# A change to a kernel

A Trainium2 kernel in raw Bass. Each change is traced through the code before it is run; then its result is given, and at the end why.

## The inputs

From the reference program:

~~~python
D_MODEL = 2048
BATCH = 1
SEQ = 256
DEPTH = 1
N_META = 16
BLOCK = 128
PAD = BLOCK - N_META
MIX_W = D_MODEL
GROUP_W = MIX_W // 4
SSM_W = GROUP_W
SSM_H = 16
SSM_G = SSM_W // SSM_H
SSM_P = 64
ML_HEADS = 4
ML_DH = GROUP_W // ML_HEADS
ML_CONV = 4
FX_HEADS = 4
FX_DH = GROUP_W // FX_HEADS
POOL_WINDOWS = (2, 4, 8, 16)
POOL_GW = GROUP_W // len(POOL_WINDOWS)
D_FF = 4 * D_MODEL
EPS = 1e-6
NEG = -1e30
IN_SPLIT = (SSM_W, GROUP_W, GROUP_W, GROUP_W, GROUP_W, ML_HEADS, ML_HEADS, GROUP_W, GROUP_W, GROUP_W, FX_HEADS, GROUP_W)
IN_COLS = sum(IN_SPLIT)
F32 = jnp.float32
_first_inputs = first_inputs
_narrow_inputs = first_inputs
DEPTH_2 = 2
MLA_HEADS = 8
MLA_NOPE_DIM = 128
MLA_ROPE_DIM = 64
MLA_V_DIM = 128
Q_LORA_RANK = 512
KV_LORA_RANK = 256
MLA_WIDTH = MLA_HEADS * MLA_V_DIM
RET_HEADS = 8
RET_QK_DIM = 128
RET_V_DIM = 128
RET_WIDTH = RET_HEADS * RET_V_DIM
RET_CHUNK = 128
MIX_WIDTH = MLA_WIDTH + RET_WIDTH
D_FF_2 = 4 * D_MODEL
Q_BLOCK = 128
def setup_inputs(seed=0):
    out = dict(first_inputs(seed))
    for name, value in second_inputs(seed + 1).items():
        if name != "x":
            out[name + "_2"] = value
    return out
def setup_inputs(seed=0):
    import zlib
    import numpy as np
    out = dict(_drawn_inputs(seed))
    spreads = {}
    factors = {'attn_norm_2': 8.0,
     'q_norm_2': 8.0,
     'kv_norm_2': 8.0,
     'w_uq_2': 4.157,
     'beta_attn_2': 64.0,
     'beta_ret_2': 8.0,
     'mlp_norm_2': 8.0,
     'final_norm_2': 7.726}
    for name, (base, spread) in spreads.items():
        noise = np.random.default_rng([zlib.crc32(name.encode()), seed]).standard_normal(out[name].shape)
        drawn = base * np.exp(spread * noise) if base else spread * noise
        out[name] = __import__('jax').numpy.asarray(drawn.astype(out[name].dtype))
    for name, factor in factors.items():
        out[name] = (out[name] * factor).astype(out[name].dtype)
    return out
~~~

## The kernel

This version passes the check below. Parts that the changes do not touch are left out, as marked.

~~~python
import math
from contextlib import ExitStack
import numpy as np
import concourse.bass as bass
from concourse import mybir
F32 = mybir.dt.float32
F32R = mybir.dt.float32r
I32 = mybir.dt.int32
ALU = mybir.AluOpType
ACT = mybir.ActivationFunctionType
AX = mybir.AxisListType
P = 128
D = 2048
KD = D // P
CHUNKS = D // 512
SEQ = 256
RT = SEQ // P
META = 16
L = META + SEQ
FF = 4 * D
EPS = 1e-6
# ... lines 22 to 28 left out
DH = 128
TAPS = 4
SSM_G, SSM_H, SSM_P = 32, 16, 64
ST = SSM_G * SSM_P // P
# ... lines 33 to 37 left out
W_IN2 = 4928
C_Q, C_KV, C_KR, C_RQ, C_RK, C_RV, C_RG = 0, 512, 768, 832, 1856, 2880, 3904
HEADS2 = 8
DN, DR = 128, 64
# ... lines 42 to 45 left out
V_PRE_MIX, V_PRE_FFN, V_LAM_RE, V_LAM_IM, V_LOG_DT, V_D, V_GLU_B, V_CONV, V_ML_G, V_POOL = (
    0, 16, 32, 48, 64, 80, 84, 92, 124, 128)
V_LAYER, V_PER_LAYER = 132, 54
V_ATTN, V_QN, V_KVN, V_BETA, V_MLP = 0, 16, 20, 22, 38
# ... lines 50 to 53 left out
def constants():
# ... lines 55 to 63 left out
    parts = dict(
        ident=np.eye(P),
        eps=np.full((P, 1), EPS),
# ... lines 67 to 73 left out
    at, place = 0, {}
# ... lines 75 to 78 left out
NORM = dict(ss=1, rsr=1, tr=8, trhi=8, xt=8)
STAGES = dict(
    first_norm=dict(ss=1, rsr=1, xn=2, tr=KD, trhi=KD, xt=KD), w_in1=dict(quad=10, tile=18, evA=36),
    w_out=dict(quad=5, half=1), post=dict(sq=RT, ssum=RT, ss=RT, mo0=CHUNKS, resid0=CHUNKS, resid=CHUNKS),
    pre_ffn=NORM, up=dict(quad=16, tile=48, uph=64, upd=64), down=dict(quad=16, sth=64, stl=64, half=1),
    col=dict(col=1), pre_attn=NORM, w_in2a=dict(quad=4, evA=4, evD=4, half=1),
# ... lines 85 to 92 stand in the diff
             5: (COL_MQ, T_MQ), 6: (COL_MQ + 512, T_MK), 7: (COL_PU, T_PU), 8: (COL_MQ + 1024, T_MV),
             9: (COL_MQ + 1536, T_MO)}
LAST = 9
def tiles_before(q):
    return 0 if q == 0 else 4 * (q - 1)
MIX_PANELS = [("mix", 0), ("glu", 0), ("glu", 1), ("mix", 1), ("glu", 2), ("glu", 3)] + [("mix", i) for i in range(2, 16)]
MIX_ORDER = (4, 5, 6, 7, 0, 1, 2, 3)
def mix_bank(r, n):
    return 4 * (n // 2) + 2 * r + n % 2
# ... lines 102 to 107 stand in the diff
class Steps:
    def __init__(self):
        self.n = {k: 0 for stage in STAGES.values() for k in stage}
        self.per_layer = {k: sum(STAGES[s].get(k, 0) for s in LAYER) for k in self.n}
        self.layer = None
    def stage(self, name):
        at = {}
        for k, steps in STAGES[name].items():
            n = self.n[k]
            at[k] = n if self.layer is None else self.layer * self.per_layer[k] + n
            self.n[k] = n + steps
        return at
    def peek(self, name):
        n = dict(self.n)
        at = self.stage(name)
        self.n = n
        return at
# ... lines 125 to 131 left out
def build(nc, A, out, place, n_const):
    with ExitStack() as ctx:
# ... lines 134 to 136 left out
        whi = sb("whi", [P, 2, 2048], F32R)
        wlo = sb("wlo", [P, 2, 2048], F32R)
        xT_at = -(-nc.sbuf_base // 32) * 32
        xT1 = sb("xT", [P, KD, 2, L], F32R)
        xT = xT1[:, :, :, :].rearrange("p k s t -> p (k s t)")[:, 0:KD * 2 * SEQ].rearrange(
            "p (k n) -> p k n", k=KD)
        under = nc.alloc_sbuf_tensor_at("under_xT", [P, KD * 2 * L], F32, offset=xT_at)
        stage_at = -(-nc.sbuf_base // 32) * 32
        stage = sb("stage", [P, 4, 2 * SEQ], F32R)
# ... lines 146 to 148 left out
        small = sb("small", [P, 2048])
        cst = sb("cst", [P, n_const])
        cols = sb("cols", [P, V_ALL])
        lcol = sb("lcol", [P, V_PER_LAYER])
        ss = sb("ss", [P, 24])
        ss_parts = ss[:, 16:24]
        rs = sb("rs", [P, 16])
        R_ATTN, R_Q, R_KV, R_MLA, R_FFN, R_POST = 0, 2, 4, 6, 8, 10
        ps = ctx.enter_context(nc.psum_tensor("ps", [P, 8, 512], F32))
        def const(name, rows=P):
            at, n = place[name]
            return cst[0:rows, at:at + n]
        ident = const("ident")
        eps = const("eps")
        select = const("select", HEADS1).rearrange("p (h n) -> p h n", h=HEADS1)
        def carve(mem, at, *shape):
            n = int(np.prod(shape))
            v = mem[:, at:at + n]
            if len(shape) == 2:
                return v.rearrange("p (a b) -> p a b", a=shape[0])
            if len(shape) == 3:
                return v.rearrange("p (a b c) -> p a b c", a=shape[0], b=shape[1])
            return v
        hT = carve(big, 0, FF // P, SEQ)
        pT = carve(big, 0, 36, L)
        WORK = 36 * L
# ... lines 175 to 179 left out
        zb = carve(big, WORK + 1024, 2, ST, 32)
# ... lines 181 to 203 left out
        FINE, COARSE = 16, L // 16
# ... lines 205 to 214 left out
        proj = carve(big, 0, RT, W_IN2)
        qn = carve(big, RT * W_IN2, RT, HEADS2, DN + DR)
        HW = RT * W_IN2 + RT * 1536
        qkT = carve(big, HW, 2, 512)
        soft = carve(big, HW + 1024, 2, 384)
        prob = carve(big, HW + 1792, 2, 384)
        probT = carve(big, HW + 2560, 2, 384)
        kv = carve(under, 4608, RT, HEADS2, 256)
        qrT = carve(small, 0, 2, SEQ)
        krT = carve(small, 512, SEQ)
# ... lines 225 to 230 stand in the diff
        pos_f = sb("pos_f", [P, RT])
        tq1, tq2 = carve(small, 1408, 8, 32), carve(small, 1664, 8, 32)
        up_lo = sb("up_lo", [P, 2, SEQ])
# ... lines 234 to 236 left out
        names = ["raw0", "raw1", "raw2", "raw3", "rawg0", "rawg1", "rawg2", "rawg3",
                 "ar", "bct", "bt", "bu", "bur", "col", "cols", "cpy", "ct", "cv1", "cv2", "dS", "em", "evA",
                 "evD", "evT", "fe", "fin", "fl", "fmix", "fn", "fp", "fsc", "ft", "fv", "fx", "g1", "g2",
                 "g3", "g4", "g5", "gel", "gn", "gsh", "gst", "hi", "hn", "ld_cst", "ld_dt", "dtr", "ld_gain", "ld_gb",
# ... lines 241 to 248 stand in the diff
            return ps[0:rows, bank, at:at + n]
        @block.sync
        def _(sp):
            st = Steps()
            def quad(Q, src, view, first=False):
                for u in range(4):
                    if not first:
                        sp.wait_ge(sig["lo"], 4 * Q + u - 3)
                    sp.dma_start(view(raw[:, u, :]), src(u)).then_inc(sig[f"raw{u}"], 16)
            def plain(width):
                return lambda slot: slot[:, 0:width]
            def tiled(k, width):
                return lambda slot: slot[:, 0:k * width].rearrange("p (k n) -> p k n", k=k)
# ... lines 262 to 265 left out
            def square(w, rows0, c0):
                return w[rows0:rows0 + 512, c0].rearrange("(k p) n -> p k n", p=P)
# ... lines 268 to 337 left out
            with sp.Fori(0, DEPTH2) as layer:
# ... lines 339 to 349 left out
                quad(st.stage("w_uq")["quad"], lambda u: w[u * P:u * P + P, :], plain(1536))
                w = of("w_ukv_2")
                quad(st.stage("w_ukv")["quad"], lambda u: w[(u % 2) * P:(u % 2) * P + P,
# ... lines 353 to 361 stand in the diff
                    st.stage(name)
                st.leave()
            for i in range(2 * RT):
                r, c = i // 2, slice(i % 2 * (D // 2), i % 2 * (D // 2) + D // 2)
                sp.wait_ge(sig["fin"], i + 1)
                sp.dma_start(out[0, r * P:(r + 1) * P, c], mo[:, r, c]).then_inc(sig["st_out"], 16)
            sp.wait_ge(sig["st_out"], 16 * 2 * RT)
        @block.tensor
        def _(pe):
            st = Steps()
            mm, tr = pe.matmul, pe.transpose
            def panel_rows(s, chunks, x_of, start, stop, at=0, bank_of=lambda r, n: 4 * r + n, free=None, half=False):
                for r in range(RT):
                    for part, w in ((0, whi), (0, wlo), (1, whi)):
                        for n, (c0, width) in enumerate(chunks):
                            bank = bank_of(r, n)
# ... lines 378 to 384 left out
            def xT_of(k):
                return lambda part, r: xT[:, k, part * SEQ + r * P:part * SEQ + (r + 1) * P]
            def need_panel(Q, u):
                pe.wait_ge(sig["lo"], 4 * Q + u + 1)
            def rows(name, ready=None, free=None, first=0, x_of=xT_of):
                at = st.stage(name)
                chunks = [(n * 512, 512) for n in range(4)]
                for k in range(KD):
                    need_panel(at["quad"], k)
                    if ready:
                        ready(k)
                    panel_rows(k % 2, chunks, x_of((first + k) % KD), k == 0, k == KD - 1, free=free if k == 0 else None,
                               half="half" in at and k == KD - 1).then_inc(sig["pan"], 1)
            def tile_banks(at, tile, ready):
                for b in range(KD // 2):
                    ready(b)
                    for j in range(2):
                        for r in range(RT):
                            last = tr(psum(b, P, at=SEQ * j + P * r), tile(2 * b + j, r), ident)
                    last.then_inc(sig["tr"], 1)
            def norm(name, resid):
                at = st.stage(name)
                tile_banks(at, lambda k, r: x[:, r, k * P:(k + 1) * P],
                           lambda b: pe.wait_ge(sig["resid"], resid["resid"] + b // 2 + 1))
                return at
            def tiles_left(at):
                return lambda r, n: pe.wait_ge(sig["xt"], at["xt"] + 4 * r + n + 1)
# ... lines 412 to 727 left out
            with pe.Fori(0, DEPTH2) as layer:
# ... lines 729 to 764 left out
                for k in range(4):
                    need_panel(at["quad"], k)
                    panel_rows(k % 2, [(0, 512), (512, 512), (1024, 512)],
                               lambda part, r: stage[:, k, part * SEQ + r * P:part * SEQ + (r + 1) * P],
                               k == 0, k == 3, bank_of=lambda r, n: Q_BANKS[r][n],
                               free=left_by_c if k == 0 else None, half=k == 3).then_inc(sig["pan"], 1)
                evq, at = at, st.stage("w_ukv")
                pe.wait_ge(sig["xt"], lora["xt"] + 3)
                def left_by_q(half):
                    def wait(r, n):
                        bank = 4 * r + 2 * half + n
# ... lines 776 to 778 left out
                for u in range(4):
                    half, k = divmod(u, 2)
                    need_panel(at["quad"], u)
                    panel_rows(u % 2, [(0, 512), (512, 512)], xT_of(k), k == 0, k == 1,
# ... lines 783 to 789 stand in the diff
                        pe.wait_ge(sig["evA"], evk["evA"] + 2)
                    if i == 8:
                        pe.wait_ge(sig["rope"], rope["rope"] + 2)
                    if i >= 2:
                        pe.wait_ge(sig["evT"], at["evT"] + (i if i >= 8 else i - 1))
# ... lines 795 to 810 left out
                def head_scores(i):
# ... lines 812 to 814 left out
                    if i >= 2:
                        pe.wait_ge(sig["dS"], at["dS"] + i - 1)
                    t = qkT[:, i % 2, :]
                    bank = 2 + i % 2
                    if i < 8:
                        mm(psum(bank, SEQ), t[:, SEQ:SEQ + P], t[:, 0:SEQ], start=True, stop=True)
                        last = mm(psum(bank, P, at=SEQ), t[:, SEQ + P:2 * SEQ], t[:, P:SEQ], start=True, stop=True)
                    else:
# ... lines 823 to 841 stand in the diff
                        v = [proj[:, r, C_RV + h * P:C_RV + (h + 1) * P] for r in range(RT)]
                    else:
# ... lines 844 to 856 stand in the diff
                    if 1 <= step < 17:
                        head_scores(step - 1)
                    if 2 <= step < 10:
                        head_values(step - 2)
                    if 11 <= step < 19:
# ... lines 862 to 877 stand in the diff
        @block.scalar
        def _(act):
            st = Steps()
            fn = act.activation
            def split(Q, u, width, used=True):
                act.wait_ge(sig[f"raw{u}"], 16 * (Q + 1))
                if used:
                    act.wait_ge(sig["pan"], 4 * Q + u - 1)
                act.copy(whi[:, u % 2, 0:width], raw[:, u, 0:width]).then_inc(sig["hi"], 1)
            def quad(Q, width, then={}, begun=0):
                for u in range(4):
                    if u >= begun:
                        split(Q, u, width)
                    if u + 1 in then:
                        then[u + 1]()
# ... lines 893 to 902 left out
            def norm_hi(at, gains, first=0, banks=range(KD // 2)):
                for b in banks:
                    act.wait_ge(sig["tr"], at["tr"] + b + 1)
                    for j in range(2):
                        k = (first + 2 * b + j) % KD
                        last = fn(xT[:, k, 0:SEQ], psum(b, SEQ, at=SEQ * j), ACT.Copy, scale=gains[:, k:k + 1])
                    last.then_inc(sig["trhi"], 1)
            def norm(name, gains, at_big, col):
                at = st.stage(name)
                def square(r):
                    fn(big[:, at_big + r * D:at_big + (r + 1) * D], x[:, r, :], ACT.Square,
                       accum_out=ss[:, col + r:col + r + 1])
                def scales():
                    square(1)
                    act.drain()
                    fn(rs[:, col:col + RT], ss[:, col:col + RT], ACT.Sqrt, scale=1.0 / D, bias=eps).then_inc(sig["ss"], 1)
                return at, square, {1: lambda: norm_hi(at, gains, banks=FIRST_BANKS),
                            2: lambda: (norm_hi(at, gains, banks=LAST_BANKS), square(0)), 3: scales}
# ... lines 921 to 924 left out
                Q, t0, u0 = at["quad"], at["tile"], at["upd"]
# ... lines 926 to 940 left out
            def down(last_tiles):
                at = st.stage("down")
                def four(i, between=None):
                    for u in range(4):
                        split(at["quad"] + i, u, D)
                        act.copy(stage[:, u, 0:SEQ], hT[:, bass.ds(i * 4 + u, 1), :].rearrange("p o n -> p (o n)"))\
                            .then_inc(sig["sth"], 1)
                        if u == 0 and between:
                            between()
                four(0, last_tiles)
                with act.Fori(1, STAGES["down"]["quad"]) as i:
                    four(i)
                return at
# ... lines 954 to 1181 left out
            with act.Fori(0, DEPTH2) as layer:
# ... lines 1183 to 1267 left out
                def decays(i):
                    if i >= 2:
                        act.wait_ge(sig["dS"], at["dS"] + i - 1)
                    fn(decay[:, i % 2, :], const("rel"), ACT.Exp, scale=LOG_GAMMA[i]).then_inc(sig["wr"], 1)
                def softmax(i):
                    m = i - 8
                    act.wait_ge(sig["nb"], at["nb"] + m + 1)
                    if m >= 2:
                        act.wait_ge(sig["xp"], at["xp"] + m - 1)
                    for r, (c0, c1) in enumerate(((0, P), (P, 384))):
# ... lines 1278 to 1324 stand in the diff
            fn(big[:, 4096:6144], x[:, 0, :], ACT.Square, accum_out=ss[:, 0:1])
            act.wait_ge(sig["resid"], st.n["resid"])
            fn(big[:, 6144:8192], x[:, 1, :], ACT.Square, accum_out=ss[:, 1:2])
            act.drain()
            fn(rs[:, 0:RT], ss[:, 0:RT], ACT.Sqrt, scale=1.0 / D, bias=eps).then_inc(sig["ss"], 1)
        @block.vector
        def _(dve):
            st = Steps()
            tt, ts, stt, copy = dve.tensor_tensor, dve.tensor_scalar, dve.scalar_tensor_tensor, dve.tensor_copy
            MUL, ADD, SUB = ALU.mult, ALU.add, ALU.subtract
            def split(Q, u, width):
                dve.wait_ge(sig["hi"], 4 * Q + u + 1)
                tt(wlo[:, u % 2, 0:width], raw[:, u, 0:width], whi[:, u % 2, 0:width].bitcast(F32), SUB).then_inc(sig["lo"], 1)
            def quad(Q, width, then={}, begun=0):
                for u in range(4):
                    if u >= begun:
                        split(Q, u, width)
                    if u + 1 in then:
                        then[u + 1]()
# ... lines 1344 to 1353 left out
            def norm_lo(at, gains, first=0, banks=range(KD // 2)):
                for b in banks:
                    dve.wait_ge(sig["trhi"], at["trhi"] + b + 1)
                    for j in range(2):
                        k = (first + 2 * b + j) % KD
                        last = stt(xT[:, k, SEQ:2 * SEQ], psum(b, SEQ, at=SEQ * j), gains[:, k:k + 1],
                                   xT[:, k, 0:SEQ].bitcast(F32), MUL, SUB)
                    last.then_inc(sig["xt"], 1)
# ... lines 1362 to 1414 left out
            def add_to_x(name, at, pan, scale=None):
                st.stage(name)
                for r in range(RT):
                    complete(r, at, pan)
                    for n in range(CHUNKS):
                        c = slice(n * 512, (n + 1) * 512)
                        if scale:
                            last = stt(x[:, r, c], psum(4 * r + n), scale(r), x[:, r, c], MUL, ADD)
                        else:
                            last = tt(x[:, r, c], x[:, r, c], psum(4 * r + n), ADD)
                        if r:
                            last.then_inc(sig["resid"], 1)
# ... lines 1427 to 1801 left out
            with dve.Fori(0, DEPTH2) as layer:
# ... lines 1803 to 1846 left out
                def q_rows():
                    dve.wait_ge(sig["pan"], 4 * q["quad"] + 4)
                    flat = qn[:, 1, :, :].rearrange("p h n -> p (h n)")
                    for bank in Q_LEAVE[1]:
                        n = Q_BANKS[1].index(bank)
                        ts(flat[:, n * 512:(n + 1) * 512], psum(bank), rs[:, R_Q + 1:R_Q + 2], None, MUL).then_inc(sig["evD"], 1)
                k = st.stage("w_ukv")
                quad(k["quad"], 1024, {1: q_rows})
                for half in range(2):
                    dve.wait_ge(sig["pan"], 4 * k["quad"] + 2 * half + 2)
                    for n in range(2):
                        ts(kv[:, 1, 4 * half + 2 * n:4 * half + 2 * n + 2, :].rearrange("p h n -> p (h n)"),
# ... lines 1859 to 1865 stand in the diff
                    bank = 2 + i % 2
                    s_ = soft[:, i % 2, :]
                    if i >= 2:
                        if i < 10:
                            dve.wait_ge(sig["vv"], at["vv"] + i - 1)
                        else:
                            dve.wait_ge(sig["pr"], at["pr"] + m - 1)
# ... lines 1873 to 1876 left out
                    else:
# ... lines 1878 to 1882 left out
                        ts(hl[:, m, 0:RT], hl[:, m, 6:6 + RT], -MLA_SCALE, None, MUL).then_inc(sig["nb"], 1)
                def weights(i):
                    m = i - 8
                    dve.wait_ge(sig["xp"], at["xp"] + m + 1)
# ... lines 1887 to 1916 stand in the diff
            dve.wait_ge(sig["ss"], st.n["ss"] + 1)
            dve.reciprocal(rs[:, 0:RT], rs[:, 0:RT])
            dve.wait_ge(sig["ld_gain"], 48)
            dve.drain()
            for r in range(RT):
                for c in (slice(0, D // 2), slice(D // 2, D)):
                    stt(mo[:, r, c], x[:, r, c], rs[:, r:r + 1], gain[:, c], MUL, MUL).then_inc(sig["fin"], 1)
        @block.gpsimd
        def _(pool):
            st = Steps()
            tt, ts = pool.tensor_tensor, pool.tensor_scalar
            MUL, ADD, SUB = ALU.mult, ALU.add, ALU.subtract
            with nc.allow_non_contiguous_dma(reason="vectors and small blocks"):
                first = P + 1
                pool.dma_start(cst[:, 0:first], A["constants"][:, 0:first]).then_inc(sig["ld_cst"], 16)
                for c, part in enumerate(("re", "im")):
                    b = A[f"ssm_b_{part}"].rearrange("o g p h -> (o g p) h").rearrange("(j q) h -> q j h", q=P)
                    pool.dma_start(load_b[:, c, :, :], b).then_inc(sig["ld_ssm"], 16)
                    cc = A[f"ssm_c_{part}"].rearrange("o g h p -> (o g h) p").rearrange("(a q) p -> q a p", q=P)
# ... lines 1936 to 2024 left out
                def add_first(at):
                    for n in range(CHUNKS):
                        pool.wait_ge(sig["mo0"], at["mo0"] + n + 1)
                        c = slice(n * 512, (n + 1) * 512)
                        tt(x[:, 0, c], x[:, 0, c], mo[:, 0, c], ADD).then_inc(sig["resid0"], 1)
# ... lines 2030 to 2033 left out
                add_first(at)
                pool.wait_ge(sig["resid"], CHUNKS)
# ... lines 2036 to 2041 stand in the diff
                    tt(t2, x2, sin, MUL)
                    pool.drain()
# ... lines 2044 to 2051 left out
                with pool.Fori(0, DEPTH2) as layer:
# ... lines 2053 to 2055 left out
                    first_panels("w_in2a")
                    b = st.stage("w_in2b")
                    for name in ("w_in2c", "lora_norm"):
# ... lines 2059 to 2065 stand in the diff
                    for r in range(RT):
                        rotate(proj[:, r, C_RQ:C_RV].rearrange("p (h n) -> p h n", h=16), 64,
                               wide(rcos, r, 16, 32, 64), wide(rsin, r, 16, 32, 64), t1, t2)
                        last = rotate(proj[:, r, C_KR:C_RQ].rearrange("p (h n) -> p h n", h=1), 32,
                                      wide(rcos, r, 1, 0, 32), wide(rsin, r, 1, 0, 32), t1[:, 0:1, 0:32], t2[:, 0:1, 0:32])
                    last.then_inc(sig["rope"], 1)
                    pool.wait_ge(sig["evA"], q["evA"] + 3)
                    pool.wait_ge(sig["evD"], q["evD"] + 3)
# ... lines 2074 to 2113 stand in the diff
                    for name in ("down", "add_ffn"):
                        st.stage(name)
                    st.leave()
                pool.wait_ge(sig["resid"], CHUNKS * (2 + 2 * DEPTH2 - 1))
# ... lines 2118 to 2122 left out
    for part in (PI_A, PI_B, PI_C):
# ... lines 2124 to 2145 left out
~~~

## The check

Each version is built for the chip and then run in the instruction-level simulator with its race detector on. The run must end, and the outputs must be finite and agree with the reference within bounds. A version can fail by a data race, a semaphore race, a deadlock, NaN or inf, wrong values, a read of memory that it has not written, or a refusal by the build. The simulator fills memory that was never written with NaN and refuses most reads of bytes that still belong to an earlier tile. The race detector takes semaphore waits and drains, with what follows from them, as order. Queue order serves between TensorE's matmuls and transposes, except in the row-tile case below; on another engine it does not order a compute instruction's write after an earlier compute instruction's read, whatever the distance. It also counts as data races, when nothing orders them, two engines on one PSUM bank and 32-partition quadrant, reads included; two matmuls from different row tiles of one tiling mode into one bank and quadrant; and two Pool instructions in which different Q7 cores both read or both write the same 16 partitions, the cores being counted from each operand's start partition. A wait on an engine's compute instruction covers its earlier compute instructions. Most reads of SBUF or PSUM bytes last written under another tensor's name are refused, padding included.

## Change 1, to the kernel above

~~~diff
--- before.py
+++ after.py
@@ -85,8 +85,9 @@
     w_in2b=dict(quad=4, evA=4, evD=4, half=1), w_in2c=dict(quad=2, evA=2, evD=2, half=1),
     lora_norm=dict(ss=1, rsr=1, tr=3, trhi=3, xt=3), w_uq=dict(quad=1, evA=3, evD=3, half=1),
     w_ukv=dict(quad=1, evA=4, evD=4), rope=dict(rope=2),
-    heads=dict(tT=16, evT=16, sc=16, wr=8, dS=16, nb=8, pr=8, xp=8, pt=8, vv=16, oo=16),
-    mixed=dict(gn=1, gsq=1, grc=1, ret=1, msum=1, mx=1, mla=1, tr=8, trhi=8, xt=8), w_o=dict(quad=4, half=1),
+    heads=dict(tT=16, evT=16, sc=16, wr=8, dS=16, nb=8, pr=8, xp=8, pt=8, vv=16, oo=8, om=8,
+               gn=1, gsq=1, grc=1, ret=4, rtr=4, rhi=4, rlo=4),
+    mixed=dict(mx=1, mla=1, tr=4, trhi=4, xt=4), w_o=dict(quad=4),
     add_o=dict(resid=CHUNKS), add_ffn=dict(resid=CHUNKS))
 U_STAGE, GATE_STAGE = 0, 1
 PROJECTED = {0: (COL_U, T_U), 2: (COL_FQ, T_FQ), 3: (COL_FQ + 512, T_FK), 4: (COL_FQ + 1024, T_FV),
@@ -102,6 +103,12 @@
 LAYER = ("col", "pre_attn", "w_in2a", "w_in2b", "w_in2c", "lora_norm", "w_uq", "w_ukv", "rope",
          "heads", "mixed", "w_o", "add_o", "pre_ffn", "up", "down", "add_ffn")
 FIRST_BANKS, LAST_BANKS = range(0, 4), range(4, 8)
+W_O_PANELS = [(0, "ret", 0), (0, "ret", 1), (1, "ret", 0), (1, "ret", 1),
+              (0, "mla", 0), (0, "mla", 1), (1, "mla", 0), (1, "mla", 1)]
+W_O_PANELS += [(c, kind, half) for c in (2, 3) for kind in ("mla", "ret") for half in (0, 1)]
+W_O_TILE = dict(ret=0, mla=HEADS2)
+def values_bank(i):
+    return 6 if i == 14 else 7
 LATENT_BANKS = (2, 3, 7)
 Q_BANKS = ((2, 3, 0), (6, 4, 5))
 Q_LEAVE = ((0, 2, 3), (4, 5, 6))
@@ -225,6 +232,8 @@
         decay = carve(small, 768, 2, SEQ)
         hl = sb("hl", [P, 8, 8])
         gstat = carve(small, 1344, 4, 16)
+        moments = carve(small, 1920, 16, 2)
+        stats6 = carve(small, 1952, RT, 6)
         rope_cs = sb("rope_cs", [P, 4 * 96])
         rcos, rsin = [carve(rope_cs, RT * 96 * i, RT, 96) for i in range(2)]
         top_row = carve(rope_cs, 0, L)
@@ -241,8 +250,8 @@
                  "ld_pos", "ld_pw", "ld_rows", "ld_ssm", "ld_x", "ld_xm", "ld_xr", "lo", "mix", "mlx", "msc", "g3f", "fxs", "fxl", "pxs", "pxl", "sxs", "sxl", "mxs", "mxl",
                  "msq", "mst", "mtr", "mx", "nb", "nh", "nv", "oo", "pan", "pl", "pm", "pr", "prm_a", "prm_b",
                  "pt", "pw", "resid", "rope", "rot", "rota", "sc", "sg", "sm", "ss", "st_out", "sth", "stl",
-                 "tT", "tr", "trhi", "upd", "uph", "vev", "vtr", "vv", "wm", "wr", "xn", "xp",
-                 "xt", "gsq", "grc", "ret", "msum", "mla", "half", "rsr", "tile", "sq", "ssum", "yps", "yst", "yt", "prm_c", "s5rot", "yev", "ld_x1", "ld_cst2", "evG", "ld_rows2", "zeros", "cpy2", "rawh0", "rawh1", "rawh2", "rawh3", "xmn", "mo0", "resid0", "zb", "zs"]
+                 "tT", "tr", "trhi", "upd", "uph", "vev", "vtr", "vv", "om", "rtr", "rhi", "rlo", "wm", "wr", "xn", "xp",
+                 "xt", "gsq", "grc", "ret", "mla", "half", "rsr", "tile", "sq", "ssum", "yps", "yst", "yt", "prm_c", "s5rot", "yev", "ld_x1", "ld_cst2", "evG", "ld_rows2", "zeros", "cpy2", "rawh0", "rawh1", "rawh2", "rawh3", "xmn", "mo0", "resid0", "zb", "zs"]
         sig = {n: ctx.enter_context(nc.semaphore(n)) for n in names}
         block = ctx.enter_context(nc.Block())
         def psum(bank, n=512, rows=P, at=0):
@@ -353,9 +362,12 @@
                                                      (u // 2) * 1024:(u // 2) * 1024 + 1024], plain(1024))
                 w = of("w_o_2")
                 Q = st.stage("w_o")["quad"]
-                for part, rows0 in ((0, HEADS2 * P), (1, 0)):
-                    with sp.Fori(0, 2) as i:
-                        quad(Q + 2 * part + i, lambda u: w[bass.ds(i * 512 + rows0 + u * P, P), :], plain(D))
+                with sp.Fori(0, 2) as i:
+                    quad(Q + i, lambda u: w[bass.ds(HEADS2 * P - i * HEADS2 * P + u % 2 * 512, 512),
+                                            u // 2 * 512:u // 2 * 512 + 512].rearrange("(k p) n -> p k n", p=P), tiled(4, 512))
+                with sp.Fori(0, 2) as i:
+                    quad(Q + 2 + i, lambda u: square(w, u * 512, bass.ds(1024 + i * 512, 512)),
+                         tiled(4, 512))
                 mlp(of("w_up_2"), of("w_down_2"))
                 for name in ("col", "pre_attn", "lora_norm", "rope", "heads", "mixed", "add_o", "pre_ffn",
                              "add_ffn"):
@@ -783,7 +795,7 @@
                                bank_of=lambda r, n: 4 * r + 2 * half + n,
                                free=left_by_q(half) if k == 0 else None).then_inc(sig["pan"], 1)
                 evk, rope = at, st.stage("rope")
-                at = st.stage("heads")
+                heads = at = st.stage("heads")
                 def head_transposes(i):
                     if i == 0:
                         pe.wait_ge(sig["rope"], rope["rope"] + 1)
@@ -823,19 +835,19 @@
                         for r, c0 in ((0, 0), (1, P)):
                             keys = (r + 1) * P
                             mm(psum(bank, keys, at=c0), t[:, r * P:(r + 1) * P], t[:, SEQ:SEQ + keys], start=True, stop=False)
-                            last = mm(psum(bank, keys, at=c0), qrT[0:DR, i % 2, r * P:(r + 1) * P], krT[0:DR, 0:keys],
+                            last = mm(psum(bank, keys, at=c0), qrT[:, i % 2, r * P:(r + 1) * P], krT[:, 0:keys],
                                       start=False, stop=True)
                     last.then_inc(sig["sc"], 1)
                 def prob_transposes(i):
                     m = i - 8
                     pe.wait_ge(sig["pr"], at["pr"] + m + 1)
-                    if m >= 2:
-                        pe.wait_ge(sig["pt"], at["pt"] + m - 1)
+                    if m:
+                        pe.wait_ge(sig["pt"], at["pt"] + m)
                     for b in range(3):
-                        last = tr(psum(4 + i % 2, P, at=b * P), prob[:, i % 2, b * P:(b + 1) * P], ident)
+                        last = tr(psum(4, P, at=b * P), prob[:, i % 2, b * P:(b + 1) * P], ident)
                     last.then_inc(sig["xp"], 1)
                 def head_values(i):
-                    h = i % 8
+                    h, bank = i % 8, values_bank(i)
                     if i < 8:
                         pe.wait_ge(sig["dS"], at["dS"] + i + 1)
                         p = soft[:, i % 2, :]
@@ -844,13 +856,45 @@
                         pe.wait_ge(sig["pt"], at["pt"] + i - 8 + 1)
                         p = probT[:, i % 2, :]
                         v = [kv[:, r, h, DN:2 * DN] for r in range(RT)]
-                    if i:
+                    if i == 0:
+                        pe.wait_ge(sig["evD"], evk["evD"] + 4)
+                    elif i <= 8:
                         pe.wait_ge(sig["oo"], at["oo"] + i)
                     else:
-                        pe.wait_ge(sig["evD"], evk["evD"] + 4)
-                    mm(psum(7, P), p[:, 0:P], v[0], start=True, stop=True)
-                    mm(psum(7, P, at=P), p[:, P:SEQ], v[0], start=True, stop=False)
-                    mm(psum(7, P, at=P), p[:, SEQ:384], v[1], start=False, stop=True).then_inc(sig["vv"], 1)
+                        pe.wait_ge(sig["om"], at["om"] + min(i - 8, 6))
+                    mm(psum(bank, P), p[:, 0:P], v[0], start=True, stop=True)
+                    mm(psum(bank, P, at=P), p[:, P:SEQ], v[0], start=True, stop=False)
+                    mm(psum(bank, P, at=P), p[:, SEQ:384], v[1], start=False, stop=True).then_inc(sig["vv"], 1)
+                def retention_transposes(p):
+                    pe.wait_ge(sig["ret"], at["ret"] + p + 1)
+                    if p:
+                        pe.wait_ge(sig["rlo"], at["rlo"] + p)
+                    for j in range(2):
+                        c = C_RQ + (2 * p + j) * P
+                        for r in range(RT):
+                            last = tr(psum(5, P, at=SEQ * j + P * r), proj[:, r, c:c + P], ident)
+                    last.then_inc(sig["rtr"], 1)
+                mixed, w_o = st.peek("mixed"), st.peek("w_o")
+                def w_o_panel(n, kks=range(4)):
+                    c, kind, half = W_O_PANELS[n]
+                    first, last_of = kind == ("ret" if c < 2 else "mla"), kind == ("mla" if c < 2 else "ret")
+                    if kks[0] == 0:
+                        need_panel(w_o["quad"], n)
+                        if n < 2:
+                            pe.wait_ge(sig["rlo"], heads["rlo"] + 2 * n + 2)
+                        if n == 2:
+                            pe.wait_ge(sig["dS"], heads["dS"] + 16)
+                        if kind == "mla":
+                            pe.wait_ge(sig["xt"], mixed["xt"] + 2 * half + 2)
+                    for r in range(RT):
+                        for kk in kks:
+                            k = W_O_TILE[kind] + 4 * half + kk
+                            for part, w in ((0, whi), (0, wlo), (1, whi)):
+                                last = mm(psum(2 * c + r), xT_of(k)(part, r), w[:, n % 2, kk * 512:kk * 512 + 512],
+                                          start=first and half == kk == part == 0 and w is whi,
+                                          stop=last_of and half == 1 and kk == 3 and part == 1)
+                    if kks[-1] == 3:
+                        last.then_inc(sig["pan"], 1)
                 for step in range(16 + 4):
                     if step < 16:
                         head_transposes(step)
@@ -862,16 +906,37 @@
                         prob_transposes(step - 3)
                     if 12 <= step:
                         head_values(step - 4)
+                    if 12 <= step < 16:
+                        retention_transposes(step - 12)
+                    if step >= 16:
+                        w_o_panel((step - 16) // 2, range(2) if step % 2 == 0 else range(2, 4))
                 at = st.stage("mixed")
-                def mixer(b):
-                    if b == 0:
-                        pe.wait_ge(sig["ret"], at["ret"] + 1)
-                    if b == 4:
-                        pe.wait_ge(sig["mla"], at["mla"] + 1)
-                tile_banks(at, lambda k, r: qn[:, r, k - 8, 0:DN] if k >= 8 else
-                           proj[:, r, C_RQ + k * P:C_RQ + (k + 1) * P], mixer)
-                rows("w_o", free=tiles_left(at), first=8)
-                at = norm("pre_ffn", st.stage("add_o"))
+                st.stage("w_o")
+                def mla_transposes():
+                    pe.wait_ge(sig["mla"], at["mla"] + 1)
+                    for b in range(4):
+                        for j in range(2):
+                            for r in range(RT):
+                                last = tr(psum(4 + b, P, at=SEQ * j + P * r), qn[:, r, 2 * b + j, 0:DN], ident)
+                        last.then_inc(sig["tr"], 1)
+                w_o_panel(2)
+                mla_transposes()
+                added = st.stage("add_o")["resid"]
+                at = st.stage("pre_ffn")
+                def x_transposes(b):
+                    pe.wait_ge(sig["resid"], added + b // 2 + 1)
+                    for j in range(2):
+                        for r in range(RT):
+                            k = 2 * b + j
+                            last = tr(psum(b, P, at=SEQ * j + P * r), x[:, r, k * P:(k + 1) * P], ident)
+                    last.then_inc(sig["tr"], 1)
+                for n in range(3, len(W_O_PANELS)):
+                    if n == 15:
+                        for b in range(6):
+                            x_transposes(b)
+                    w_o_panel(n)
+                for b in range(6, 8):
+                    x_transposes(b)
                 down(up(at))
                 st.stage("add_ffn")
                 st.leave()
@@ -1278,47 +1343,66 @@
                         last = fn(prob[:, i % 2, c0:c1], soft[:, i % 2, c0:c1], ACT.Exp, scale=MLA_SCALE,
                                   bias=hl[:, m, r:r + 1], accum_out=hl[:, m, 2 + r:3 + r])
                     last.then_inc(sig["pr"], 1)
-                def head_out(i):
-                    h = i % 8
-                    act.wait_ge(sig["vv"], at["vv"] + i + 1)
-                    o = psum(7, SEQ).rearrange("p (r n) -> p r n", r=RT)
-                    if i < 8:
-                        last = act.copy(proj[:, :, C_RQ + h * P:C_RQ + (h + 1) * P], o)
-                    else:
-                        act.wait_ge(sig["pt"], at["pt"] + i - 8 + 1)
-                        for r in range(RT):
-                            fn(proj[:, r, C_RK + h * P:C_RK + (h + 1) * P], o[:, r, :], ACT.Square,
-                               scale=hl[:, h, 4 + r:5 + r], accum_out=gstat[:, 3, 8 * r + h:8 * r + h + 1])
-                            last = fn(qn[:, r, h, 0:DN], o[:, r, :], ACT.Copy, scale=hl[:, h, 4 + r:5 + r])
-                    last.then_inc(sig["oo"], 1)
+                def retention_out(h):
+                    act.wait_ge(sig["vv"], at["vv"] + h + 1)
+                    act.copy(proj[:, :, C_RQ + h * P:C_RQ + (h + 1) * P],
+                             psum(values_bank(h), SEQ).rearrange("p (r n) -> p r n", r=RT)).then_inc(sig["oo"], 1)
+                def retention_hi(p):
+                    act.wait_ge(sig["rtr"], at["rtr"] + p + 1)
+                    for h in (2 * p, 2 * p + 1):
+                        last = fn(xT[:, h, 0:SEQ], psum(5, SEQ, at=SEQ * (h % 2)), ACT.Copy,
+                                  scale=lcol[:, V_BETA + HEADS2 + h:V_BETA + HEADS2 + h + 1])
+                    last.then_inc(sig["rhi"], 1)
                 for step in range(16 + 4):
                     if step < 16:
                         transposed(step)
                     if 1 <= step < 9:
                         decays(step - 1)
                     if 2 <= step < 10:
-                        head_out(step - 2)
+                        retention_out(step - 2)
+                    if step == 5:
+                        split(w_o["quad"], 0, D)
+                    if step == 10:
+                        act.wait_ge(sig["gn"], at["gn"] + 1)
+                        fn(gstat[:, 2, :], moments[:, :, 1], ACT.Sqrt, bias=eps).then_inc(sig["gsq"], 1)
+                    if 13 <= step < 17:
+                        retention_hi(step - 13)
                     if 10 <= step < 18:
                         softmax(step - 2)
-                    if 12 <= step:
-                        head_out(step - 4)
-                    if step == 16:
-                        act.wait_ge(sig["gn"], mixed["gn"] + 1)
-                        fn(gstat[:, 2, :], gstat[:, 1, :], ACT.Sqrt, scale=1.0 / P, bias=eps).then_inc(sig["gsq"], 1)
-                    if step == 18:
-                        split(w_o["quad"], 0, D)
-                mixed, at = st.stage("mixed"), st.stage("w_o")
-                def mixed_hi():
-                    act.wait_ge(sig["msum"], mixed["msum"] + 1)
+                    if step == 14:
+                        split(w_o["quad"], 1, D)
+                heads, mixed, at = at, st.stage("mixed"), st.stage("w_o")
+                def w_o_split(n):
+                    split(at["quad"] + n // 4, n % 4, D)
+                def mla_scales():
+                    act.wait_ge(sig["om"], heads["om"] + HEADS2)
+                    for r in range(RT):
+                        fn(proj[:, r, C_RK:C_RV].rearrange("p (h n) -> p h n", h=HEADS2), qn[:, r, :, 0:DN], ACT.Square,
+                           accum_out=ss[:, R_MLA + r:R_MLA + r + 1])
+                    act.drain()
                     fn(rs[:, R_MLA:R_MLA + RT], ss[:, R_MLA:R_MLA + RT], ACT.Sqrt, scale=1.0 / (HEADS2 * DN), bias=eps)\
                         .then_inc(sig["mx"], 1)
-                    norm_hi(mixed, lcol[:, V_BETA:V_BETA + KD], first=8)
-                quad(at["quad"], D, {1: mixed_hi}, begun=1)
-                with act.Fori(1, 4) as i:
-                    quad(at["quad"] + i, D)
+                def mla_hi():
+                    for b in range(4):
+                        act.wait_ge(sig["tr"], mixed["tr"] + b + 1)
+                        for h in (2 * b, 2 * b + 1):
+                            last = fn(xT[:, HEADS2 + h, 0:SEQ], psum(4 + b, SEQ, at=SEQ * (h % 2)), ACT.Copy,
+                                      scale=lcol[:, V_BETA + h:V_BETA + h + 1])
+                        last.then_inc(sig["trhi"], 1)
+                w_o_split(2)
+                mla_scales()
+                w_o_split(3)
+                w_o_split(4)
+                mla_hi()
+                for n in range(5, len(W_O_PANELS)):
+                    w_o_split(n)
+                w_o_done = 4 * at["quad"] + len(W_O_PANELS)
                 st.stage("add_o")
                 pre, _, then = norm("pre_ffn", lcol[:, V_MLP:V_MLP + KD], 12288, R_FFN)
-                down(up(then))
+                def first_hi():
+                    act.wait_ge(sig["pan"], w_o_done)
+                    norm_hi(pre, lcol[:, V_MLP:V_MLP + KD], banks=FIRST_BANKS)
+                down(up({**then, 1: first_hi}))
                 st.stage("add_ffn")
                 st.leave()
             act.wait_ge(sig["resid"], st.n["resid"] - CHUNKS + 1)
@@ -1859,7 +1943,7 @@
                            psum(4 + 2 * half + n), rs[:, R_KV + 1:R_KV + 2], None, MUL).then_inc(sig["evD"], 1)
                 st.stage("rope")
                 at = st.stage("heads")
-                mixed = st.peek("mixed")
+                w_o = st.peek("w_o")
                 def scores(i):
                     m = i - 8
                     dve.wait_ge(sig["sc"], at["sc"] + i + 1)
@@ -1887,30 +1971,82 @@
                     if m >= 2:
                         dve.wait_ge(sig["vv"], at["vv"] + i - 1)
                     dve.reciprocal(hl[:, m, 4:4 + RT], hl[:, m, 2:2 + RT])
-                    copy(probT[:, i % 2, :], psum(4 + i % 2, 384)).then_inc(sig["pt"], 1)
-                for step in range(16 + 4):
+                    copy(probT[:, i % 2, :], psum(4, 384)).then_inc(sig["pt"], 1)
+                def moments_of(h):
+                    dve.wait_ge(sig["oo"], at["oo"] + h + 1)
+                    for r in range(RT):
+                        dve.bn_stats(stats6[:, r, :], proj[:, r, C_RQ + h * P:C_RQ + (h + 1) * P])
+                    dve.drain()
+                    for r in range(RT):
+                        last = dve.bn_aggr(moments[:, 8 * r + h, :], stats6[:, r, :])
+                    dve.drain()
+                    return last
+                def retention_lo(p):
+                    dve.wait_ge(sig["rhi"], at["rhi"] + p + 1)
+                    for h in (2 * p, 2 * p + 1):
+                        last = stt(xT[:, h, SEQ:2 * SEQ], psum(5, SEQ, at=SEQ * (h % 2)),
+                                   lcol[:, V_BETA + HEADS2 + h:V_BETA + HEADS2 + h + 1], xT[:, h, 0:SEQ].bitcast(F32), MUL, SUB)
+                    last.then_inc(sig["rlo"], 1)
+                def mla_out(i):
+                    h = i % 8
+                    dve.wait_ge(sig["vv"], at["vv"] + i + 1)
+                    o = psum(values_bank(i), SEQ).rearrange("p (r n) -> p r n", r=RT)
+                    for r in range(RT):
+                        last = ts(qn[:, r, h, 0:DN], o[:, r, :], hl[:, h, 4 + r:5 + r], None, MUL)
+                    last.then_inc(sig["om"], 1)
+                for step in range(16 + 5):
+                    if 13 <= step:
+                        mla_out(step - 5)
+                    if step == 10:
+                        moments_of(7).then_inc(sig["gn"], 1)
                     if 1 <= step < 17:
                         scores(step - 1)
+                    if 3 <= step < 10:
+                        moments_of(step - 3)
+                    if step == 6:
+                        split(w_o["quad"], 0, D)
+                    if step == 10:
+                        dve.wait_ge(sig["gsq"], at["gsq"] + 1)
+                        dve.reciprocal(gstat[:, 2, :], gstat[:, 2, :]).then_inc(sig["grc"], 1)
                     if 11 <= step < 19:
                         weights(step - 3)
-                    if step == 17:
-                        dve.wait_ge(sig["gsq"], mixed["gsq"] + 1)
-                        dve.reciprocal(gstat[:, 2, :], gstat[:, 2, :]).then_inc(sig["grc"], 1)
-                mixed, heads, at = st.stage("mixed"), at, st.stage("w_o")
-                split(at["quad"], 0, D)
-                dve.wait_ge(sig["oo"], heads["oo"] + 16)
-                dve.tensor_reduce(ss[:, R_MLA:R_MLA + RT], gstat[:, 3, :].rearrange("p (r h) -> p r h", r=RT), AX.X, ADD)\
-                    .then_inc(sig["msum"], 1)
+                    if 13 <= step < 17:
+                        retention_lo(step - 13)
+                    if step == 15:
+                        split(w_o["quad"], 1, D)
+                    if step == 19:
+                        split(w_o["quad"], 2, D)
+                mixed, at = st.stage("mixed"), st.stage("w_o")
+                def w_o_split(n):
+                    split(at["quad"] + n // 4, n % 4, D)
+                def mla_lo():
+                    for b in range(4):
+                        dve.wait_ge(sig["trhi"], mixed["trhi"] + b + 1)
+                        for h in (2 * b, 2 * b + 1):
+                            last = stt(xT[:, HEADS2 + h, SEQ:2 * SEQ], psum(4 + b, SEQ, at=SEQ * (h % 2)),
+                                       lcol[:, V_BETA + h:V_BETA + h + 1], xT[:, HEADS2 + h, 0:SEQ].bitcast(F32), MUL, SUB)
+                        last.then_inc(sig["xt"], 1)
+                def add_columns(c):
+                    dve.wait_ge(sig["pan"], 4 * at["quad"] + (6, 8, 12, 16)[c])
+                    cc = slice(512 * c, 512 * c + 512)
+                    for r in range(RT):
+                        last = tt(x[:, r, cc], x[:, r, cc], psum(2 * c + r), ADD)
+                    last.then_inc(sig["resid"], 1)
                 dve.wait_ge(sig["mx"], mixed["mx"] + 1)
                 dve.reciprocal(rs[:, R_MLA:R_MLA + RT], rs[:, R_MLA:R_MLA + RT])
                 dve.drain()
                 for r in range(RT):
                     last = ts(qn[:, r, :, 0:DN], qn[:, r, :, 0:DN], rs[:, R_MLA + r:R_MLA + r + 1], None, MUL)
                 last.then_inc(sig["mla"], 1)
-                quad(at["quad"], D, {1: lambda: norm_lo(mixed, lcol[:, V_BETA:V_BETA + KD], first=8)}, begun=1)
-                with dve.Fori(1, 4) as i:
-                    quad(at["quad"] + i, D)
-                add_to_x("add_o", at, 4 * at["quad"] + 16)
+                w_o_split(3)
+                w_o_split(4)
+                mla_lo()
+                for n in range(5, len(W_O_PANELS)):
+                    w_o_split(n)
+                    if n in (7, 9, 13):
+                        add_columns((7, 9, 13).index(n))
+                add_columns(3)
+                st.stage("add_o")
                 at = down(up(norm("pre_ffn", lcol[:, V_MLP:V_MLP + KD], R_FFN, 2, "up")))
                 add_to_x("add_ffn", at, 4 * at["quad"] + 64, ffn_scale)
                 st.leave()
@@ -2036,6 +2172,9 @@
                 gains(A["g_post_ffn"])
                 st.stage("down")
                 add_first(st.stage("post"))
+                pool.wait_ge(sig["resid"], 2 * CHUNKS)
+                pool.memset(small[DR:P, 0:3 * SEQ], 0.0)
+                pool.drain()
                 def rotate(head, half, cos, sin, t1, t2):
                     x1, x2 = head[..., 0:half], head[..., half:2 * half]
                     tt(t1, x1, sin, MUL)
@@ -2059,7 +2198,7 @@
                         st.stage(name)
                     q = st.stage("w_uq")
                     st.stage("w_ukv")
-                    rope, heads, mixed = st.stage("rope"), st.stage("heads"), st.stage("mixed")
+                    rope, heads = st.stage("rope"), st.stage("heads")
                     pool.wait_ge(sig["evA"], b["evA"] + 2)
                     pool.wait_ge(sig["evD"], b["evD"] + 2)
                     t1, t2 = carve(big, HW, 16, 64), carve(big, HW + 1024, 16, 64)
@@ -2074,40 +2213,24 @@
                     for r in range(RT):
                         last = rotate(qn[:, r, :, DN:DN + DR], 32, wide(rcos, r, 8, 0, 32), wide(rsin, r, 8, 0, 32), tq1, tq2)
                     last.then_inc(sig["rope"], 1)
-                    pool.wait_ge(sig["oo"], heads["oo"] + 8)
-                    ret = proj[:, :, C_RQ:C_RK].rearrange("p r (h n) -> p r h n", h=HEADS2)
-                    sq = proj[:, :, C_RV:C_RG].rearrange("p r (h n) -> p r h n", h=HEADS2)
-                    heads8 = lambda i, r: gstat[:, i, 8 * r:8 * r + 8]
-                    over = lambda v: v.unsqueeze(2).to_broadcast([P, HEADS2, P])
-                    def totals(dst):
-                        n = P // 4
-                        while n:
-                            pool.drain()
-                            to = sq[:, :, :, 0:n] if n > 1 else dst
-                            last = tt(to, sq[:, :, :, 0:n], sq[:, :, :, n:2 * n], ADD)
-                            n //= 2
-                        return last
-                    means, variances = (gstat[:, i, :].rearrange("p (r h n) -> p r h n", r=RT, n=1) for i in range(2))
-                    tt(sq[:, :, :, 0:64], ret[:, :, :, 0:64], ret[:, :, :, 64:P], ADD)
-                    totals(means)
+                    pool.wait_ge(sig["grc"], heads["grc"] + 1)
+                    for r in range(RT):
+                        y = proj[:, r, C_RQ:C_RQ + 2 * P].rearrange("p (h n) -> p h n", h=2)
+                        tt(y, y, moments[:, 8 * r:8 * r + 2, 0:1].to_broadcast([P, 2, P]), SUB)
                     pool.drain()
-                    ts(gstat[:, 0, :], gstat[:, 0, :], 1.0 / P, None, MUL)
-                    pool.drain()
-                    for r in range(RT):
-                        tt(ret[:, r, :, :], ret[:, r, :, :], over(heads8(0, r)), SUB)
-                    pool.drain()
-                    for r in range(RT):
-                        tt(sq[:, r, :, :], ret[:, r, :, :], ret[:, r, :, :], MUL)
-                    pool.drain()
-                    tt(sq[:, :, :, 0:64], sq[:, :, :, 0:64], sq[:, :, :, 64:P], ADD)
-                    totals(variances).then_inc(sig["gn"], 1)
-                    for r in range(RT):
-                        tt(proj[:, r, C_RQ:C_RK], proj[:, r, C_RQ:C_RK], proj[:, r, C_RG:W_IN2], MUL)
-                    pool.drain()
-                    pool.wait_ge(sig["grc"], mixed["grc"] + 1)
-                    for r in range(RT):
-                        last = tt(ret[:, r, :, :], ret[:, r, :, :], over(heads8(2, r)), MUL)
-                    last.then_inc(sig["ret"], 1)
+                    for p in range(4):
+                        for h in (2 * p, 2 * p + 1):
+                            for r in range(RT):
+                                y, i = proj[:, r, C_RQ + h * P:C_RQ + (h + 1) * P], 8 * r + h
+                                if p:
+                                    ts(y, y, moments[:, i, 0:1], gstat[:, 2, i:i + 1], SUB, MUL)
+                                else:
+                                    ts(y, y, gstat[:, 2, i:i + 1], None, MUL)
+                        pool.drain()
+                        c = slice(C_RQ + 2 * p * P, C_RQ + 2 * (p + 1) * P)
+                        g = slice(C_RG + 2 * p * P, C_RG + 2 * (p + 1) * P)
+                        tt(proj[:, :, c], proj[:, :, c], proj[:, :, g], MUL).then_inc(sig["ret"], 1)
+                    st.stage("mixed")
                     for name in ("w_o", "add_o", "pre_ffn"):
                         st.stage(name)
                     first_panels("up")
~~~

### Trace

1. Hunks in order.
- `STAGES`: `oo` drops to 8; `om`, `rtr`, `rhi`, `rlo` are new; `ret` becomes 4; `w_o` loses `half`.
- New panel tables and `values_bank` (bank 6 for i=14, else 7). `moments` and `stats6` go into `small`. Semaphore names change.
- SP: `w_o` weights arrive as 512x512 squares.
- PE: 128-row rope scores, one prob bank (4), retention transposes (bank 5), 16 `w_o` panels, MLA transposes (banks 4-7), early `x_transposes`.
- ACT and DVE: new evacuations, bn statistics, column adds. Pool: a memset and a shorter normalisation.

2. Space in `small`: `tq2` ends at 1664+256=1920. `moments` takes 1920..1952, `stats6` 1952..1964, below 2048. `gstat` takes 1344..1408 and does not overlap them. No SBUF growth.

3. SP panels. In the first loop the row is `1024 - i*1024 + u%2*512` and the column `u//2*512`. i=0 gives (0,ret,0),(0,ret,1),(1,ret,0),(1,ret,1); i=1 gives the MLA rows. The second loop has rows `u*512` and columns 1024+512i: mla0, mla1, ret0, ret1. Both match `W_O_PANELS`. The subtraction of a loop value inside `bass.ds` is a small builder question with nothing printed against it.

4. Weight slots. Panel n reads `w[:, n % 2]`. `split` waits `pan >= 4Q+u-1`, so panel n-2 is complete. At ACT step 5, `split(w_o["quad"],0,D)` needs only the third `w_ukv` panel, the last user of slot 0. `split(...,1)` needs all four. The DVE writes `wlo` after `hi`, which carries the same order.

5. Which data does each panel read? Retention head h goes to `xT[:, h]` with beta column 8+h and weight rows 1024+128h; MLA goes to tile 8+h with beta column h and rows 128h. The old code paired the same values. `under` aliases `xT`, and `kv` starts at 4608, tile 9. Retention writes end at element 4096, so live `kv` survives. MLA writes start after `tr`, which PE raises after `head_values(15)`. Tiles 8..15 are rewritten under the name `xT` before they are read.

6. Bank 7 and bank 6. `head_values(0)` waits `evD`+4. i=1..8 wait `oo` 1..8. i=9 waits `om` 1, i=13 waits 5, i=14 waits 6 in bank 6. i=15 waits `om` 6, meaning `mla_out(13)` has left bank 7. Bank 6 was last read by ACT from the rope transposes, which the `evT` wait of `head_scores(15)` covers. The order holds.

7. Bank 4: `prob_transposes` with m waits `pt >= m`, the previous copy out. Bank 5: pair p waits `rlo >= p`; the DVE raised it after waiting `rhi`, so ACT has read as well. At m=0 and p=0 the `w_ukv` reads are covered by `evD`.

8. Can the step loops deadlock? Step 10: DVE `moments_of(7)` needs `oo` 8, given by ACT at step 9. It raises `gn` before `scores(9)`. ACT raises `gsq` before `softmax(8)`; the DVE then raises `grc`. Nothing circular.
Step 12: PE waits `ret` 1 after `head_values(8)`; Pool needs only `grc` and its own rope work.
Step 13: DVE `mla_out(8)` has `vv` 9 from PE step 12. `head_values(9)` waits for that `mla_out(8)`. `retention_lo(0)` needs `rhi`, from `rtr` of PE step 12; PE's pair 1 then takes `rlo` 1.
Step 18: `prob_transposes(15)` needs `pt` 7, `head_values(14)` needs `om` 6, and DVE step 18 starts with `mla_out(13)`, whose `vv` 14 is from PE step 17.
DVE step 19 `split(2)` needs ACT's split 2, which waits for `pan` of panel 0 at PE step 17. `mla_out(15)` runs at DVE step 20. No cycle.

9. Same-engine reads on DVE. `mla_out` uses `hl[...,4:6]` from `reciprocal`. The copy after it raises `pt`, PE waits on it and raises `vv`, which `mla_out` waits on. `bn_stats`, drain, `bn_aggr`, drain protects `stats6` in both directions. The `gn` increment sits on the last `bn_aggr`, which covers earlier ones. The Trainium skill warns that the DVE pipeline flush does not secure a same-engine read-after-write; here drains or semaphores stand.

10. Statistics. Column 1 of `moments` is a variance, so the Sqrt needs no 1/P. Pool subtracts the mean for heads 0-1 by `tt`, drains, then scales; other heads use one `ts` with SUB, MUL. Each pair drains before the gate product. `ret` comes four times, matching `STAGES`. Pool operands are SBUF only.

11. MLA norm. ACT waits `om` 8, squares `qn` into the dead `C_RK` region, drains, then takes Sqrt and raises `mx`. DVE reciprocal, drain, and in-place scale follow `mx`, so ACT's reads are finished. `mla` releases PE, and it also implies banks 4-7 are empty.

12. `w_o` banks are 2c+r. Panel 0 needs banks 0 and 1 empty; `head_scores(15)` at step 16 uses `qkT`, evacuated from the last transposes. Its exact wait line is left out. Panel 2 waits `dS` 16, freeing banks 2 and 3. Panel 8 uses banks 4 and 5 after `xt` 2, panel 12 uses 6 and 7 after `xt` 4 from panel 5. `start` is true once per bank, on half 0, kk 0, part 0, `whi`. The Trainium skill says that such a first matmul clears the accumulate bits of its whole bank and written quadrants. Each open group has its own bank, so none is cleared midway.

13. Adds. c=0 ends with panel 5 (`pan` 6), c=1 with 7 (8), c=2 with 11 (12), c=3 with 15 (16), as in `(6, 8, 12, 16)`. The DVE places them after splits 7, 9, 13 and 15, whose own waits are already 6, 8, 12, 14; no stall cycle. Four `resid` increments match CHUNKS.

14. Early `x_transposes(0..5)` before panel 15 need `resid` 1..3, and bank b belongs to columns b//2, so data and bank are both ready. Would ACT then overwrite `xT` tiles 4..7, still read by panel 15? `first_hi` waits `pan` at quad*4+16 before writing. PE reaches panel 15 without anything from `first_hi`. Closed.

15. Rope scores read `qrT[:, ...]` and `krT[:, ...]` on 128 rows. Who writes rows 64..127? `pool.memset(small[DR:P, 0:3 * SEQ], 0.0)` covers 0..768 exactly, both tiles, same tensor name. It is drained before Pool's `rope` increment, on which PE waits. It starts after `resid` 8, the end of the first model. The printed carves in the layer loop write only above 768 apart from the rope tiles. Some uses of `small` are left out, so a hidden writer of those rows cannot be excluded, though none is printed.

16. Weighing: no printed line gives a race, cycle or wrong operand. The riskiest new accesses are the early `xT` overwrite, closed by `act.wait_ge(sig["pan"], w_o_done)`, and the 128-row rope read, closed by the Pool memset. The remaining doubt is in left-out users of `small` and builder details. The forecast is a pass.

Verdict before the run: it passes the check (chance of passing: 80 in 100).

### Result

The version passed the check. It also gave the right result on a Trainium2 chip.

## Why change 1 passed

A near version failed with a data race:

~~~text
PsumBankConflict: PSUM bank conflict (core 0): DVE READ(ps) and the earlier PE WRITE(ps) both use PSUM bank 5, partitions 0-31, and nothing orders them: the earlier instruction is PE instruction #7384 and engine DVE is only synchronized with PE instructions through #7377.
Prior Instruction I-6207 :  PE Matmult out=[dt.float32@ps_set+2944:[[4096, 128], [1, 128]]] in=[dt.float32@cst_set:[[2177, 128], [1, 128]], dt.float32@big_set+5888:[[16384, 128], [1, 128]]] start_tensor_calc=True stop_tensor_calc=True is_transpose=True tile_size=(128, 128) tile_position=(0, 0)  update:S[rtr]++1
[cut]
~~~

From that version to this one (the hunks that bear on the fault; 5 others are left out):

~~~diff
--- before.py
+++ after.py
@@ -1971,5 +1972,5 @@
                         dve.wait_ge(sig["vv"], at["vv"] + i - 1)
                     dve.reciprocal(hl[:, m, 4:4 + RT], hl[:, m, 2:2 + RT])
-                    copy(probT[:, i % 2, :], psum(4 + i % 2, 384)).then_inc(sig["pt"], 1)
+                    copy(probT[:, i % 2, :], psum(4, 384)).then_inc(sig["pt"], 1)
                 def moments_of(h):
                     dve.wait_ge(sig["oo"], at["oo"] + h + 1)
~~~

The easiest place to break was the new split of banks 4 and 5. `prob_transposes` now writes every block to bank 4, with `psum(4, P, at=b * P)`, and `retention_transposes` takes bank 5. The DVE must therefore read bank 4, and `copy(probT[:, i % 2, :], psum(4, 384))` does. `pe.wait_ge(sig["pt"], at["pt"] + m)` keeps the single buffer safe.

The near version kept `psum(4 + i % 2, 384)`, so an odd i read bank 5. Its message names a DVE read against the PE transpose that updates `rtr`. Output offset 2944 is 5*512+384, and input 5888 is 4928+832+128: pair 0, j=1, r=1.

The read is likely `weights(9)`. Its `xp` wait fits #7377: three matmuls of `head_values(8)` and four retention transposes follow, which gives #7384. Only `rtr` marks those four, and this copy does not wait for it.

The rule comes from the message: two engines used bank 5, partitions 0-31, with nothing ordering them. The Trainium skill's PSUM page calls such an overlap a hardware error. The near copy would also have fetched the wrong bank for odd i (not run that far).

In this version, within the `heads` step loop, the DVE reads bank 5 only in `retention_lo`, which waits `rhi`, raised by ACT after `rtr`.

The trace in hindsight. Step 7 decided it: bank 4 waits "`pt >= m`, the previous copy out", and bank 5 waits `rlo`. It did not quote the DVE copy's own bank, the single operand on which the near version failed. Step 8's counts hold on recount: `om` 6 means `mla_out(8)` to `mla_out(13)`, and `vv` 14 comes from PE step 17. Step 13's 6, 8, 12, 16 also hold. The pass settles the builder question of step 3 about the subtraction inside `bass.ds`. It also settles the doubts of steps 12 and 15, which rested on left-out lines: the wait for banks 0 and 1, and a hidden writer of rows 64 to 127 of `small`.

To carry over. When a change folds a double-buffered PSUM tile into one bank and gives the freed bank to another stage, check that the writer, the reader and the reuse wait all name the new bank and depth.
